# A change to a kernel

A Trainium2 kernel in Tile. Each change is traced through the code before it is run; then its result is given, and at the end why.

## The inputs

From the reference program:

~~~python
D_MODEL = 2048
BATCH = 1
SEQ = 512
DEPTH = 1
D_RWKV = D_MODEL // 2
D_POOL = D_MODEL - D_RWKV
HEAD_SIZE = 64
N_HEADS = D_RWKV // HEAD_SIZE
DECAY_LORA = 64
ICLR_LORA = 64
VRES_LORA = 32
POOL_WINDOWS = (2, 4, 8, 16)
N_POOL_GROUPS = len(POOL_WINDOWS)
POOL_GROUP_DIM = D_POOL // N_POOL_GROUPS
D_PLE = 256
N_SHIFT = 3 * D_RWKV + DECAY_LORA + ICLR_LORA
N_IN = N_SHIFT + D_RWKV + 2 * D_POOL
RMS_EPS = 1e-6
GN_EPS = 64e-5
KK_EPS = 1e-12
kernel_name = "hybrid_rwkv7_multiscale_pool_trunk"
_drawn_inputs = setup_inputs
def setup_inputs(seed: int = 0) -> dict:
    key = jax.random.key(seed)
    ks = jax.random.split(key, 24)
    f32 = jnp.float32
    nrm = lambda k, s, sc: jax.random.normal(k, s, f32) * sc
    L = DEPTH
    return {
        "x": nrm(ks[0], (BATCH, SEQ, D_MODEL), 1.0),
        "p": nrm(ks[1], (DEPTH, BATCH, SEQ, D_PLE), 1.0),
        "norm_g": 1.0 + nrm(ks[2], (L, D_MODEL), 0.02),
        "w_in": nrm(ks[3], (L, D_MODEL, N_IN), D_MODEL ** -0.5),
        "mu": jax.random.uniform(ks[4], (L, N_SHIFT), f32),
        "w0": jax.random.uniform(ks[5], (L, D_RWKV), f32, minval=-6.0, maxval=1.0),
        "w_up": nrm(ks[6], (L, DECAY_LORA, D_RWKV), 0.1 * DECAY_LORA ** -0.5),
        "a0": nrm(ks[7], (L, D_RWKV), 0.1),
        "a_up": nrm(ks[8], (L, ICLR_LORA, D_RWKV), 0.1 * ICLR_LORA ** -0.5),
        "v0": nrm(ks[9], (L - 1, D_RWKV), 0.1),
        "v_down": nrm(ks[10], (L - 1, D_RWKV, VRES_LORA), D_RWKV ** -0.5),
        "v_up": nrm(ks[11], (L - 1, VRES_LORA, D_RWKV), 0.5 * VRES_LORA ** -0.5),
        "k_k": 0.85 + nrm(ks[12], (L, D_RWKV), 0.02),
        "k_a": 1.0 + nrm(ks[13], (L, D_RWKV), 0.02),
        "r_k": nrm(ks[14], (L, N_HEADS, HEAD_SIZE), 0.1),
        "ln_w": 1.0 + nrm(ks[15], (L, D_RWKV), 0.02),
        "ln_b": nrm(ks[16], (L, D_RWKV), 0.01),
        "w_pool": nrm(ks[17], (L, N_POOL_GROUPS, POOL_GROUP_DIM, POOL_GROUP_DIM), POOL_GROUP_DIM ** -0.5),
        "pool_scale": 0.5 + nrm(ks[18], (L, D_POOL), 0.05),
        "w_out": nrm(ks[19], (L, D_MODEL, D_MODEL), D_MODEL ** -0.5),
        "w_ple": nrm(ks[20], (L, D_PLE, D_MODEL), D_PLE ** -0.5),
        "w_pg": nrm(ks[21], (L, D_MODEL, D_MODEL), D_MODEL ** -0.5),
        "b_pg": nrm(ks[22], (L, D_MODEL), 0.01),
        "final_g": 1.0 + nrm(ks[23], (D_MODEL,), 0.02),
    }
def setup_inputs(seed=0):
    import zlib
    import numpy as np
    out = dict(_drawn_inputs(seed))
    spreads = {}
    factors = {'norm_g': 3.573,
     'w_up': 52.104,
     'a0': 3.607,
     'a_up': 3.809,
     'k_k': 200.0,
     'k_a': 7.509,
     'ln_w': 64.0,
     'ln_b': 200.0,
     'pool_scale': 21.985,
     'b_pg': 200.0,
     'final_g': 23.773,
     'p': 8.0,
     'w_ple': 8.0,
     'w_pg': 8.0}
    for name, (base, spread) in spreads.items():
        noise = np.random.default_rng([zlib.crc32(name.encode()), seed]).standard_normal(out[name].shape)
        drawn = base * np.exp(spread * noise) if base else spread * noise
        out[name] = __import__('jax').numpy.asarray(drawn.astype(out[name].dtype))
    for name, factor in factors.items():
        out[name] = (out[name] * factor).astype(out[name].dtype)
    return out
~~~

## The kernel

This version passes the check below. Parts that the changes do not touch are left out, as marked.

~~~python
import math
from contextlib import ExitStack
import concourse.bass as bass
import concourse.tile as tile
from concourse import mybir
from concourse.masks import make_identity
from concourse._compat import with_exitstack
F32 = mybir.dt.float32
F32R = mybir.dt.float32r
I32 = mybir.dt.int32
AF = mybir.ActivationFunctionType
ALU = mybir.AluOpType
P = 128
T = 512
D = 2048
KT = D // P
NT = T // P
DR = 1024
NJ = DR // P
LORA = 64
C = 64
NCH = T // C
DPLE = 256
WINDOWS = (2, 4, 8, 16)
O_R, O_K, O_V, O_L, O_G = 0, DR, 2 * DR, 3 * DR, 3 * DR + 128
O_U, O_GP = O_G + DR, O_G + 2 * DR
KAPPA = math.exp(-0.5)
CK = 4
@with_exitstack
def trunk_kernel(ctx: ExitStack, tc: tile.TileContext, x, p, norm_g, w_in, mu, w0, w_up, a0, a_up,
                 k_k, k_a, r_k, ln_w, ln_b, w_pool, pool_scale, w_out, w_ple, w_pg, b_pg, final_g, out):
    nc = tc.nc
    PSUM = bass.MemoryType.PSUM
    x, p, w_in, w_out, w_ple, w_pg = x[0], p[0, 0], w_in[0], w_out[0], w_ple[0], w_pg[0]
    out = out[0]
    cst = ctx.enter_context(tc.tile_pool(name="cst", bufs=1))
    dram = ctx.enter_context(tc.tile_pool(name="dram", bufs=2, space=bass.MemoryType.DRAM))
    wp = ctx.enter_context(tc.tile_pool(name="wp", bufs=4))
    hp = ctx.enter_context(tc.tile_pool(name="hp", bufs=1))
    s2 = ctx.enter_context(ExitStack())
    psA = s2.enter_context(tc.tile_pool(name="psA", bufs=2, space=PSUM))
    psM = s2.enter_context(tc.tile_pool(name="psM", bufs=3, space=PSUM))
    sx = ctx.enter_context(ExitStack())
    xp = sx.enter_context(tc.tile_pool(name="xp", bufs=4))
    psX = sx.enter_context(tc.tile_pool(name="psX", bufs=3, space=PSUM))
    xs = []
    def load_x(tt, parts):
        xt = xp.tile([P, D], F32, name=f"xt{tt}", tag="xt")
        w_ = D // parts
        for i in range(parts):
            nc.sync.dma_start(out=xt[:, i * w_:(i + 1) * w_], in_=x[tt * P:(tt + 1) * P, i * w_:(i + 1) * w_])
        xs.append(xt)
    load_x(0, 4)
    ngr = xp.tile([KT, P], F32, name="ngr", bufs=1)
    nc.sync.dma_start(out=ngr, in_=norm_g[0].rearrange("(r c) -> r c", c=P))
    load_x(1, 4)
    epsr = cst.tile([P, 1], F32, name="epsr")
    nc.gpsimd.memset(epsr, 1e-6)
    warm = cst.tile([P, 1], F32, name="warm")
    nc.scalar.activation(warm, epsr, AF.Sqrt)
    ident = cst.tile([P, P], F32, name="ident")
    make_identity(nc, ident)
    def keep_if(ap, pattern, cmp, base, mult, fill=0.0):
        nc.gpsimd.affine_select(out=ap, in_=ap, pattern=pattern, compare_op=cmp, fill=fill,
                                base=base, channel_multiplier=mult)
    blkf = xp.tile([P, P], F32, name="blkf", bufs=1)
# ... lines 67 to 69 left out
    blk = cst.tile([P, P], F32R, name="blk")
    nc.vector.tensor_copy(blk, blkf)
    seg = cst.tile([P, T], F32, name="seg")
    nc.gpsimd.memset(seg, 1.0)
    nc.gpsimd.memset(seg.rearrange("p (c t) -> p c t", t=C)[:, :, 0:1], 0.0)
    msk = cst.tile([P, 3, C], F32, name="msk")
    nc.gpsimd.memset(msk, 1.0)
    for h in range(2):
        rows = slice(64 * h, 64 * h + 64)
        for i in range(3):
            keep_if(msk[rows, i, :], [[1, C]], ALU.is_ge, -(i % 2), -1)
    i32 = cst.tile([P, 8, 32], F32, name="i32")
# ... lines 82 to 92 left out
    prow = xp.tile([nr, P], F32, name="prow", bufs=1)
    prm = cst.tile([P, nr], F32, name="prm")
    ngc = cst.tile([P, KT], F32, name="ngc")
    dprm = cst.tile([P, 25 + 9 * 8], F32, name="dprm")
    def pc(n_, i):
        return prm[:, col[n_] + i:col[n_] + i + 1]
    def dp(o, i):
        return dprm[:, o + i:o + i + 1]
    hhi = hp.tile([P, KT, T], F32R, name="hhi", tag="ahi")
    hlo = hp.tile([P, KT, T], F32R, name="hlo", tag="alo")
    def wsplit(src, kt, n, nm):
        raw = wp.tile([P, kt, n], F32, name=f"raw_{nm}", tag="raw")
        nc.sync.dma_start(out=raw, in_=src)
        hi = wp.tile([P, kt, n], F32R, name=f"whi_{nm}", tag="whi")
        lo = wp.tile([P, kt, n], F32R, name=f"wlo_{nm}", tag="wlo")
        nc.scalar.copy(hi, raw)
        nc.vector.tensor_tensor(lo, raw, hi.bitcast(F32), ALU.subtract)
        return hi, lo
    def split(hi, lo, src):
        c_ = nc.scalar.copy(hi, src)
        nc.vector.tensor_tensor(lo, src, hi.bitcast(F32), ALU.subtract)
        return c_
    def rsqrt(y, v, t):
        nc.vector.tensor_scalar(y.bitcast(I32), v.bitcast(I32), -0.5, float(0x5F3759DF), ALU.mult, ALU.add)
        nc.vector.tensor_scalar(v, v, -0.5, None, ALU.mult)
        for _ in range(3):
            if v.shape[-1] * v.shape[1] == 1:
                nc.vector.scalar_tensor_tensor(t, y, v, y, ALU.mult, ALU.mult)
            else:
                nc.vector.tensor_tensor(t, y, v, ALU.mult)
                nc.vector.tensor_tensor(t, t, y, ALU.mult)
            nc.vector.scalar_tensor_tensor(y, t, 1.5, y, ALU.add, ALU.mult)
    pin = [False]
    def mm(*a, **k):
        i = nc.tensor.matmul(*a, **k)
        return tc.keep_in_program_order(i) if pin[0] else i
    def tr(*a):
        i = nc.tensor.transpose(*a)
        return tc.keep_in_program_order(i) if pin[0] else i
    def mm3(ps, wh, wl, xh, xl, first, last):
        mm(ps, wh, xh, start=first, stop=False)
        mm(ps, wh, xl, start=False, stop=False)
        return mm(ps, wl, xh, start=False, stop=last)
    plan, ready = [], {}
    def plan_cols(c0, nm):
        for c in range(KT // CK):
            plan.append((nm, c, w_in[c * CK * P:(c + 1) * CK * P, c0:c0 + P].rearrange("(k p) n -> p k n", p=P), CK, P))
    def chunk(nm, c, ahead=2):
        while (nm, c) not in ready or ahead > 0:
            if (nm, c) in ready:
                ahead -= 1
            if not plan:
                break
            n_, c_, src, kt, w_ = plan.pop(0)
            if (n_, c_) not in ready:
                ready[n_, c_] = wsplit(src, kt, w_, f"{n_}_{c_}")
        return ready.pop((nm, c))
    yd = dram.tile([KT, P, T], F32, name="yd", bufs=1)
    LORD = (2, "l", "l", "l", "l", 3)
# ... lines 152 to 154 left out
    EC = 512
# ... lines 156 to 164 left out
    pled = dram.tile([T, D], F32, name="pled", bufs=1)
    plan_cols(O_L, "l")
    for kind, nm, j in jobs:
# ... lines 168 to 171 left out
        elif kind == "e":
            for k in range(2):
                plan.append((f"e{j}_{k}", 0, w_ple[k * P:(k + 1) * P, j * EC:(j + 1) * EC].unsqueeze(1), 1, EC))
        else:
            g, i = j // 4, j % 2
# ... lines 177 to 182 left out
    for k in order[:4]:
        plan.append((f"o0_{k}", 0, w_out[k * P:(k + 1) * P, 0:EC].unsqueeze(1), 1, EC))
    lraw = []
    def load_l():
        n_, c_, src, kt, w_ = plan.pop(0)
        raw = wp.tile([P, kt, w_], F32, name=f"raw_{n_}_{c_}", tag="raw")
        nc.sync.dma_start(out=raw, in_=src)
        lraw.append(raw)
    for step in LORD:
# ... lines 192 to 195 left out
    for n_, src, r_ in names:
        flat = src[0].rearrange("h n -> (h n)") if n_ == "r_k" else src[0]
        nc.sync.dma_start(out=prow[col[n_]:col[n_] + r_, :], in_=flat.rearrange("(r c) -> r c", c=P))
    WPOS, SPOS = (5, 7, 9, 11), (5, 10)
    def stats(tt, parts=2):
        w_ = D // parts
        ss = xp.tile([P, parts], F32, name=f"ss{tt}", tag="ss")
        for i in range(parts):
            cs = slice(i * w_, (i + 1) * w_)
            junk = xp.tile([P, w_], F32, name=f"junk{tt}_{i}", tag=f"junk{i % 2}", bufs=2)
            if i % 2 == 0:
# ... lines 207 to 210 left out
        rs = xp.tile([P, 1], F32, name=f"rs{tt}", tag="rs")
        nc.vector.tensor_reduce(rs, ss, mybir.AxisListType.X, ALU.add)
        nc.scalar.activation(rs, rs, AF.Sqrt, bias=epsr, scale=1.0 / D)
        nc.vector.reciprocal(rs, rs)
        for i in range(4):
            cs = slice(i * D // 4, (i + 1) * D // 4)
            if i % 2 == 1:
                nc.scalar.activation(xs[tt][:, cs], xs[tt][:, cs], AF.Copy, scale=rs)
# ... lines 219 to 221 left out
    pt = psM.tile([P, T], F32, name="pt_prm", tag="m")
# ... lines 223 to 225 left out
    zl = psA.tile([P, T], F32, name="zl", tag="acc")
    def half(hf):
        return slice(256 * hf, 256 * hf + 256)
    def xt_half(hf, d):
        hc = half(hf)
        pt = (psM, psX)[d % 2].tile([P, T], F32, name=f"pt_h{hf}_{d}", tag="mx"[d % 2])
        for i in range(2):
            src = xs[2 * hf + i][:, d * P:(d + 1) * P]
            nc.tensor.transpose(pt[:, i * P:(i + 1) * P], src, ident)
        nc.scalar.activation(hhi[:, d, hc], pt[:, 0:256], AF.Copy, scale=ngc[:, d:d + 1])
        nc.vector.scalar_tensor_tensor(hlo[:, d, hc], pt[:, 0:256], ngc[:, d:d + 1], hhi[:, d, hc].bitcast(F32),
                                       ALU.mult, ALU.subtract)
    def z_half(hf, d):
        hc = half(hf)
        wh, wl = wl_[d // CK]
        mm3(zl[:, hc], wh[:, d % CK, :], wl[:, d % CK, :], hhi[:, d, hc], hlo[:, d, hc], d == 0, d == KT - 1)
    wl_ = []
    for d in range(KT):
        xt_half(0, d)
        if d in WPOS:
            c = len(wl_)
            wh = wp.tile([P, CK, P], F32R, name=f"whi_l_{c}", tag="whi")
            wl = wp.tile([P, CK, P], F32R, name=f"wlo_l_{c}", tag="wlo")
# ... lines 249 to 257 left out
    pt = psM.tile([P, T], F32, name="pt_prm", tag="m")
# ... lines 259 to 262 left out
    for g, win in enumerate(WINDOWS):
        t_ = cst.tile([P, win], F32, name=f"rc{g}")
        for i in range(win):
            nc.gpsimd.memset(t_[:, i:i + 1], win / min(i + 1, win))
        rc.append(t_)
    def derived(o, n_, cnt, m_, a_):
        nc.vector.tensor_scalar(dprm[:, o:o + cnt], prm[:, col[n_]:col[n_] + cnt], m_, a_, ALU.mult, ALU.add)
    derived(0, "mu", 25, -1.0, 1.0)
    derived(25, "a0", 8, 0.5, 0.0)
# ... lines 272 to 280 left out
    pp = spp.enter_context(tc.tile_pool(name="pp", bufs=2))
    s2a = ctx.enter_context(ExitStack())
    rw = s2a.enter_context(tc.tile_pool(name="rw", bufs=1))
    psS = s2a.enter_context(tc.tile_pool(name="psS", bufs=1, space=PSUM))
    psY = s2a.enter_context(tc.tile_pool(name="psY", bufs=2, space=PSUM))
    pin[0] = True
    wab = {}
    def load_ab(j):
        jc = slice(j * P, (j + 1) * P)
        w2 = []
        for nm, src in (("u", w_up), ("a", a_up)):
            raw = rw.tile([P, P], F32, name=f"{nm}r{j}", tag=f"l{nm}r")
            for h in range(2):
                nc.scalar.dma_start(out=raw[64 * h:64 * h + 64, :], in_=src[0, :, jc])
            w2.append((raw, rw.tile([P, P], F32R, name=f"{nm}s{j}", tag=f"l{nm}s")))
        wab[j] = w2
    load_ab(0)
    sbd = [rw.tile([P, P], F32, name=f"sbd{i}") for i in range(2)]
    zsp = [rw.tile([P, P], F32, name=f"zs{i}") for i in range(2)]
    uaz = [rw.tile([P, P], F32R, name=f"uaz{i}") for i in range(2)]
    nc.gpsimd.memset(uaz[0][64:128, :].bitcast(F32), 0.0)
    nc.gpsimd.memset(uaz[1][0:64, :].bitcast(F32), 0.0)
    for t_ in sbd + zsp:
        nc.gpsimd.memset(t_, 0.0)
    def shifted(ps, dst, mi):
        nc.scalar.activation(dst, ps, AF.Copy, scale=dp(0, mi))
        nc.vector.scalar_tensor_tensor(dst[:, 1:T], ps[:, 0:T - 1], pc("mu", mi), dst[:, 1:T], ALU.mult, ALU.add)
    def silu2(ps, dst):
        nc.scalar.activation(dst, ps, AF.Tanh, scale=0.5)
        nc.vector.scalar_tensor_tensor(dst, dst, 1.0, ps, ALU.add, ALU.mult)
    la = rw.tile([P, T], F32, name="la", tag="t", bufs=4)
    shifted(zl, la, 24)
    nc.scalar.activation(la[0:64, :], la[0:64, :], AF.Tanh)
    lal = rw.tile([P, T], F32R, name="lal")
    hh = []
    for nm, rows in (("u", slice(0, 64)), ("a", slice(64, 128))):
        dup = rw.tile([P, T], F32, name=f"dup_{nm}", tag="t", bufs=4)
        for h in range(2):
            nc.scalar.dma_start(out=dup[64 * h:64 * h + 64, :], in_=la[rows, :])
        t_ = rw.tile([P, T], F32R, name=f"{nm}hh")
        nc.scalar.copy(t_, dup)
        nc.vector.tensor_tensor(lal[rows, :], dup[rows, :], t_[rows, :].bitcast(F32), ALU.subtract)
        hh.append(t_)
    uhh, ahh = hh
    zt, dhl = {}, {}
    place = [0]
    def zcols(ps, nm):
        for c in range(KT // CK):
            wh, wl = chunk(nm, c)
            for k in range(CK):
                kk = c * CK + k
                mm3(ps, wh[:, k, :], wl[:, k, :], hhi[:, kk, :], hlo[:, kk, :], kk == 0, kk == KT - 1)
                place[0] = 3 * (kk + 1)
                yield 3
    def pool_unit(n):
        g, i = n // 4, n % 2
        win = WINDOWS[g]
        ps = psA.tile([P, T], F32, name=f"zb{n}", tag="acc")
        yield from zcols(ps, f"b{n}")
        if n % 4 < 2:
            u_ = pp.tile([P, T], F32, name=f"u{n}", tag="u")
            nc.scalar.copy(u_, ps)
            s_ = u_
            w_ = 1
            while w_ < win:
                n_ = pp.tile([P, T], F32, name=f"sw{n}_{w_}", tag="sw")
                nc.vector.tensor_tensor(n_[:, w_:T], s_[:, w_:T], s_[:, 0:T - w_], ALU.add)
                nc.vector.tensor_copy(n_[:, 0:w_], s_[:, 0:w_])
                s_, w_ = n_, 2 * w_
            nc.vector.tensor_tensor(s_[:, 0:win], s_[:, 0:win], rc[g], ALU.mult)
            nc.vector.scalar_tensor_tensor(u_, s_, 1.0 / win, u_, ALU.mult, ALU.subtract)
            if i == 0:
                dhl[g] = (pp.tile([P, 2, T], F32R, name=f"dh{g}", tag="dh", bufs=1),
                          pp.tile([P, 2, T], F32R, name=f"dl{g}", tag="dl", bufs=1))
            dh, dl = dhl[g]
            split(dh[:, i, :], dl[:, i, :], u_)
            return
        dh, dl = dhl[g]
        sgp = pp.tile([P, T], F32, name=f"sgp{n}", tag="sgp", bufs=1)
        silu2(ps, sgp)
        pq = psM.tile([P, T], F32, name=f"pp{n}", tag="m")
# ... lines 362 to 369 left out
    def embed_unit(ec):
        ws = [chunk(f"e{ec}_{k}", 0) for k in range(2)]
        for tt in range(NT):
            ts_ = slice(tt * P, (tt + 1) * P)
            pq = (psA, psM)[tt % 2].tile([P, EC], F32, name=f"pple{ec}_{tt}", tag=("acc", "m")[tt % 2])
            for k in range(2):
                wh, wl = ws[k]
                phi, plo = phl[k]
                mm(pq, phi[:, ts_], wh[:, 0, :], start=k == 0, stop=False)
                mm(pq, phi[:, ts_], wl[:, 0, :], start=False, stop=False)
                mm(pq, plo[:, ts_], wh[:, 0, :], start=False, stop=k == 1)
                if k == 0:
                    yield 3
            t_ = pp.tile([P, EC], F32, name=f"ple{ec}_{tt}", tag=("u", "sw")[tt % 2])
            nc.scalar.copy(t_, pq)
            nc.scalar.dma_start(out=pled[ts_, ec * EC:(ec + 1) * EC], in_=t_)
            yield 3
    def stream():
        for kind, nm, j in jobs:
# ... lines 389 to 394 left out
            if kind == "p":
                for k in range(2):
                    pt = psM.tile([P, T], F32, name=f"ppt{k}", tag="m")
                    for tt in range(NT):
                        tr(pt[:, tt * P:(tt + 1) * P], pn[0][:, tt, k * P:(k + 1) * P], ident)
                    a_ = rw.tile([P, T], F32R, name=f"phi{k}", tag=("sk", "sr")[k], bufs=2)
                    b_ = rw.tile([P, T], F32R, name=f"plo{k}", tag=("sv", "sg")[k], bufs=2)
# ... lines 402 to 405 left out
            ps = psA.tile([P, T], F32, name=f"z{nm}{j}", tag="acc")
            yield from zcols(ps, f"{nm}{j}")
            t_ = rw.tile([P, T], F32, name=f"s{nm}{j}", tag=f"s{nm}", bufs=2)
            if nm == "g":
                silu2(ps, t_)
            else:
                shifted(ps, t_, {"r": 0, "k": 8, "v": 16}[nm] + j)
            zt[nm, j] = t_
    big = stream()
    debt = [0]
    def pump(n):
        debt[0] += n
        while debt[0] > 0:
            c = next(big, None)
            if c is None:
                debt[0] = 0
                return
            debt[0] -= c
    def pump_to(n):
        debt[0] += n
        unit, half = sum(HC), HC[2]
        off = (place[0] + debt[0]) % unit
        debt[0] += min((-off, half - off, unit - off), key=abs)
        pump(0)
    def need(nm, j):
        while (nm, j) not in zt:
            if next(big, None) is None:
                assert (nm, j) in zt
        return zt[nm, j]
    pws, kks, late = {}, {}, [None]
    H1, H2, H3, H4, H5, HE = 6, 12, 20, 8, 13, 32
    def decay_and_rate(j):
        (ur, us), (ar_, as_) = wab.pop(j)
        for raw, st, z_, lo, hi in ((ur, us, uaz[0], slice(64, 128), slice(0, 64)),
                                    (ar_, as_, uaz[1], slice(0, 64), slice(64, 128))):
            nc.scalar.copy(st, raw)
            nc.scalar.copy(z_[hi, :], raw[hi, :])
            nc.vector.tensor_tensor(st[lo, :], raw[lo, :], st[lo, :].bitcast(F32), ALU.subtract)
        ps = psM.tile([P, T], F32, name=f"pu{j}", tag="m")
        mm(ps, us, uhh, start=True, stop=False)
        mm(ps, uaz[0], lal, start=False, stop=True)
        sig = rw.tile([P, T], F32, name=f"sig{j}", tag="t", bufs=4)
        nc.scalar.activation(sig, ps, AF.Tanh, scale=0.5, bias=dp(81, j))
        nc.vector.tensor_scalar(sig, sig, 0.5, 0.5, ALU.mult, ALU.add)
        nc.vector.tensor_tensor_scan(sig, seg, sig, 0.0, ALU.mult, ALU.add)
        pw = rw.tile([P, NCH, C + 1], F32, name=f"pw{j}", tag="pw", bufs=2)
        ipw = rw.tile([P, NCH, C], F32, name=f"ipw{j}", tag="ipw")
        nc.gpsimd.memset(pw[:, :, 0:1], 1.0)
        sig3 = sig.rearrange("p (c t) -> p c t", t=C)
        nc.scalar.activation(pw[:, :, 1:C + 1], sig3, AF.Exp, scale=-KAPPA)
        nc.scalar.activation(ipw, sig3, AF.Exp, scale=KAPPA)
        ps = psM.tile([P, T], F32, name=f"pa{j}", tag="m")
        mm(ps, as_, ahh, start=True, stop=False)
        mm(ps, uaz[1], lal, start=False, stop=True)
        tha = rw.tile([P, T], F32, name=f"tha{j}", tag="tha")
        nc.scalar.activation(tha, ps, AF.Tanh, scale=0.5, bias=dp(25, j))
        pws[j] = (pw, ipw, tha)
    st_ = {}
    def prepare_key(j):
        k_ = need("k", j)
        kk = rw.tile([P, T], F32, name=f"kk{j}", tag="kk")
        nc.scalar.activation(kk, k_, AF.Square, scale=pc("k_k", j))
        kqh = rw.tile([P, T], F32R, name=f"kqh{j}", tag="t", bufs=4)
        kql = rw.tile([P, T], F32R, name=f"kql{j}", tag="t", bufs=4)
        split(kqh, kql, kk)
        kks[j] = (kk, kqh, kql)
    def norm_key(j):
        kk, kqh, kql = kks[j]
        ps = psM.tile([P, T], F32, name=f"pss{j}", tag="m")
        mm(ps, blk, kqh, start=True, stop=False)
        mm(ps, blk, kql, start=False, stop=True)
        late[0] = nc.vector.tensor_scalar(kk, ps, 1e-24, None, ALU.max)
    def scale_key(j):
        k_, kk = need("k", j), kks[j][0]
        nc.vector.reciprocal(kk, kk)
        nc.vector.scalar_tensor_tensor(kk, k_, pc("k_k", j), kk, ALU.mult, ALU.mult)
        kks[j] = kk
    def prepare(j):
# ... lines 484 to 488 left out
        ar = rw.tile([P, NCH // 2, 4, C], F32, name=f"ar{j}", tag="ar", bufs=2)
        bk = rw.tile([P, NCH // 2, 4, C], F32, name=f"bk{j}", tag="bk")
# ... lines 491 to 493 left out
        kp = rw.tile([P, T], F32, name=f"kp{j}", tag="kp")
        nc.vector.tensor_scalar(kp, tha, dp(33, j), dp(41, j), ALU.mult, ALU.add)
        nc.vector.tensor_tensor(kp, kp, k_, ALU.mult)
        nc.vector.tensor_scalar(tha, tha, 0.5, 0.5, ALU.mult, ALU.add)
        nc.vector.tensor_tensor(ar[:, :, 0::3, :], r_.rearrange("p (q c t) -> p q c t", c=2, t=C),
                                pw4[:, :, :, 1:C + 1], ALU.mult)
        nc.vector.tensor_tensor(bk[:, :, 0::3, :], kp.rearrange("p (q c t) -> p q c t", c=2, t=C), i4, ALU.mult)
        nc.vector.scalar_tensor_tensor(kp, r_, dp(49, j), kp, ALU.mult, ALU.mult)
        kph = rw.tile([P, T], F32R, name=f"kph{j}", tag="t", bufs=4)
        kpl = rw.tile([P, T], F32R, name=f"kpl{j}", tag="t", bufs=4)
# ... lines 504 to 509 left out
    def scores(j):
        ar, bk, v_ = (st_[j][n_] for n_ in ("ar", "bk", "v_"))
        kph, kpl = st_[j].pop("kp")
        ps = psM.tile([P, T], F32, name=f"pbo{j}", tag="m")
        mm(ps, blk, kph, start=True, stop=False)
        mm(ps, blk, kpl, start=False, stop=True)
        bv = rw.tile([P, T], F32, name=f"bv{j}", tag="bv", bufs=2)
        nc.vector.tensor_tensor(bv, ps, v_, ALU.mult)
        mt = rw.tile([P, 2, 8, 2, C], F32, name=f"mt{j}", tag="mt", bufs=2)
        pm = [[psM.tile([P, T], F32, name=f"pm{j}_{par}0", tag="m"),
               psY.tile([P, T], F32, name=f"pm{j}_{par}1", tag="y")] for par in range(2)]
        for par in range(2):
            for q in range(4):
                for h in range(2):
                    rows = slice(64 * h, 64 * h + 64)
                    mm(pm[par][h][:, q * P:(q + 1) * P], bk[rows, q, 2 * par:2 * par + 2, :],
                       ar[rows, q, 2 * par:2 * par + 2, :], start=True, stop=True)
        for par in range(2):
            for h in range(2):
                nc.vector.tensor_tensor(mt[:, par, h::2, :, :],
                                        pm[par][h].rearrange("p (u a t) -> p u a t", u=4, a=2),
                                        msk[:, par:par + 2, :].unsqueeze(1).to_broadcast([P, 4, 2, C]), ALU.mult)
        nd = dram.tile([2, 2, 8, 32, 32], F32, name=f"nd{j}", tag="nd")
        for par in range(2):
            pb = 64 * (1 - par)
            for b in range(2):
                rows = slice(pb + 32 * b, pb + 32 * b + 32)
                nc.sync.dma_start(out=nd[par, b].rearrange("u r c -> r u c"),
                                  in_=mt[rows, par, :, 1 - par, 32 * b:32 * b + 32])
        nb = []
        for i in range(2):
            t_ = rw.tile([P, 16, 32], F32, name=f"n32{j}_{i}", tag=("kk", "kp")[i])
            nc.sync.dma_start(out=t_, in_=nd[:, :, :, 16 * i:16 * i + 16, :].rearrange(
                "a b u r c -> (a b u) r c").unsqueeze(0).to_broadcast([4, 32, 16, 32]))
            nb.append(t_)
        st_[j].update(mt=mt, nb=nb, bv=bv)
    def invert(j):
        nb = st_[j].pop("nb")
        xw = rw.tile([P, 8, 32], F32, name=f"xw{j}", tag="xw")
        tm = rw.tile([P, 8, 32], F32, name=f"tm{j}", tag="tm")
        for s in range(31):
            n_, w_ = s // 4 + 1, 31 - s
            xin = i32 if s == 0 else xw
            nc.vector.tensor_tensor(tm[:, 0:n_, 0:w_], xin[:, 0:n_, s:s + 1].to_broadcast([P, n_, w_]),
                                    nb[s // 16][:, s % 16:s % 16 + 1, s + 1:32].to_broadcast([P, n_, w_]), ALU.mult)
            if s == 0:
                nc.gpsimd.tensor_copy(xw, i32)
            nc.vector.tensor_tensor(xw[:, 0:n_, s + 1:32], xw[:, 0:n_, s + 1:32], tm[:, 0:n_, 0:w_], ALU.add)
            yield
        xd = dram.tile([2, 2, 8, 8, 4, 32], F32, name=f"xd{j}", tag="xd")
        for q in range(4):
            nc.sync.dma_start(out=xd[:, :, :, :, q, :].rearrange("a b u i c -> (a b u) i c"),
                              in_=xw[32 * q:32 * q + 32])
        x1 = rw.tile([P, 8, C], F32, name=f"x1{j}", tag="x1", bufs=2)
        nc.gpsimd.memset(x1, 0.0)
        for par in range(2):
            pb = 64 * (1 - par)
            for b in range(2):
                nc.sync.dma_start(out=x1[pb + 32 * b:pb + 32 * b + 32, :, 32 * b:32 * b + 32],
                                  in_=xd[par, b].rearrange("u i q c -> (i q) u c"))
        st_[j]["x1"] = x1
    def gather(j):
        d = st_[j]
        bk, v_, mt = d.pop("bk"), d.pop("v_"), d["mt"]
        if j + 1 < NJ:
            prepare_key(j + 1)
            decay_and_rate(j + 1)
        uv = rw.tile([P, NCH, P], F32, name=f"uv{j}", tag="uv")
        ps = psM.tile([P, T], F32, name=f"pv{j}", tag="m")
        for tt in range(NT):
            tr(ps[:, tt * P:(tt + 1) * P], v_[:, tt * P:(tt + 1) * P], ident)
        pv = ps.rearrange("p (t c) -> p t c", c=P)
        nc.scalar.copy(uv[0:64, 0::2, :], pv[0:64])
        nc.scalar.copy(uv[64:128, 1::2, :], pv[64:128])
        bkn = rw.tile([P, NCH, P], F32, name=f"bkn{j}", tag="bkn")
        for hf in range(2):
            ps = psM.tile([P, T], F32, name=f"pbk{j}_{hf}", tag="m")
            for i in range(4):
                ch = 4 * hf + i
                tr(ps[:, i * P:(i + 1) * P], bk[:, ch // 2, 2 * (ch % 2):2 * (ch % 2) + 2, :], ident)
            nc.scalar.copy(bkn[:, 4 * hf:4 * hf + 4, :], ps.rearrange("p (c n) -> p c n", n=P))
        pump(H4)
        ps = psM.tile([P, 8, C], F32, name=f"pmv{j}", tag="m")
        for u in range(8):
            for par in range(2):
                pb, kb = 64 * (1 - par), 64 * par
                h = u % 2
                mm(ps[pb:pb + 64, u, :], mt[kb:kb + 64, par, u, 1 - par, :],
                   uv[kb:kb + 64, 2 * (u // 2) + par, 64 * h:64 * h + 64], start=True, stop=True)
        mv = rw.tile([P, 4, P], F32, name=f"mv{j}", tag="mv")
        nc.scalar.copy(zsp[0][64:128, :].rearrange("p (h t) -> p h t", h=2), ps[64:128, 0:2, :])
        nc.scalar.copy(mv.rearrange("p q (h t) -> p (q h) t", h=2), ps)
        d.update(uv=uv, bkn=bkn, mv=mv)
        if j + 1 < NJ:
            norm_key(j + 1)
# ... lines 605 to 607 left out
        pump(HX)
        x1 = d["x1"]
        def units(fn):
            for u in range(8):
                for par in range(2):
                    fn(u, par, 64 * (1 - par))
        y1 = rw.tile([P, 8, 32], F32, name=f"y1{j}", tag="tm")
        with tc.issue_after(late[0].ins):
            for pb in (0, 64):
                yt = nc.vector.transpose(y1[pb:pb + 32], x1[pb:pb + 32, :, 0:32])
        if j + 1 < NJ:
            with tc.issue_after(yt.ins):
                scale_key(j + 1)
        ps3 = psM.tile([P, 8, 32], F32, name=f"pq2{j}", tag="m")
        units(lambda u, par, pb: mm(ps3[pb + 32:pb + 64, u, :],
                                                  mt[pb:pb + 32, par, u, 1 - par, 32:64],
                                                  y1[pb:pb + 32, u, :], start=True, stop=True,
                                                  tile_position=(pb, pb + 32)))
        q2t = rw.tile([P, 8, 32], F32, name=f"q2{j}", tag="xw")
        for pb in (0, 64):
            nc.scalar.copy(q2t[pb + 32:pb + 64], ps3[pb + 32:pb + 64])
        pump(H1)
        ps4 = psM.tile([P, 8, 32], F32, name=f"px2{j}", tag="m")
        units(lambda u, par, pb: mm(ps4[pb:pb + 32, u, :], q2t[pb + 32:pb + 64, u, :],
                                                  x1[pb + 32:pb + 64, u, 32:64], start=True, stop=True,
                                                  tile_position=(pb + 32, pb)))
        for pb in (0, 64):
            nc.scalar.copy(x1[pb:pb + 32, :, 32:64], ps4[pb:pb + 32])
        pump(H1)
    def recur(j, work, between):
        d = st_.pop(j)
        pw, ar, mt, bv, uv, bkn, mv, x1 = (d[n_] for n_ in ("pw", "ar", "mt", "bv", "uv", "bkn", "mv", "x1"))
        hop = [0]
        HC1, HC2, HC3 = HC
        lead = [None]
        def step():
            hop[0] += 1
            if hop[0] > HS:
                with tc.issue_after(lead[0].ins):
                    for _ in range(HN):
                        next(work, None)
        ysb = rw.tile([P, NT, P], F32, name=f"ysb{j}", tag="t", bufs=4)
        py = None
        for ch in range(NCH):
            par, q = ch % 2, ch // 2
            pb = 64 * (1 - par)
            cur, nxt = sbd[ch % 2], sbd[(ch + 1) % 2]
            pcc = pw[:, ch, C:C + 1]
            sl = slice((ch % 4) * P, (ch % 4 + 1) * P)
            if ch % 4 == 0:
                py = psY.tile([P, T], F32, name=f"py{j}_{ch}", tag="y")
            zs = zsp[par]
            if ch > 0:
                mm(py[:, sl], ar[:, q, 2 * par:2 * par + 2, :], cur, start=ch in (1, 4), stop=True,
                                 skip_group_check=True)
                with tc.high_priority(offset=HP):
                    lead[0] = nc.vector.tensor_tensor(zs[pb:pb + 64], py[pb:pb + 64, sl], mv[pb:pb + 64, q, :],
                                                      ALU.add)
                step()
                pump(HC1)
            psu = psS.tile([P, T], F32, name=f"pu{j}_{ch}", tag="s")
            mm(psu[:, 0:P], x1[:, 2 * q:2 * q + 2, :], zs, start=True, stop=True)
            for h in range(2):
                hc = slice(64 * h, 64 * h + 64)
                with tc.high_priority(offset=HP):
                    nc.scalar.copy(uv[pb:pb + 64, ch, hc], psu[hc, hc])
            step()
            pump(HC2)
            if ch < NCH - 1:
                pss = psS.tile([P, T], F32, name=f"ps{j}_{ch}", tag="s")
                mm(pss[:, 0:P], bkn[:, ch, :], uv[:, ch, :], start=True, stop=True)
                for h in range(2):
                    hc = slice(64 * h, 64 * h + 64)
                    with tc.high_priority(offset=HP):
                        if ch == 0:
                            lead[0] = nc.vector.tensor_scalar(nxt[hc, hc], pss[hc, hc], pcc[hc], None, ALU.mult)
                        else:
                            lead[0] = nc.vector.scalar_tensor_tensor(nxt[hc, hc], pss[hc, hc], pcc[hc], s0p[hc, :],
                                                                     ALU.mult, ALU.add)
                s0p = rw.tile([P, C], F32, name=f"s0p{j}_{ch}", tag="s0p", bufs=2)
                pcn = pw[:, ch + 1, C:C + 1]
                if ch < NCH - 2:
                    for h in range(2):
                        hc = slice(64 * h, 64 * h + 64)
                        nc.gpsimd.tensor_scalar(s0p[hc, :], nxt[hc, hc], pcn[hc], None, ALU.mult)
            if ch % 4 == 3:
                for qq in range(2):
                    for h in range(2):
                        for pr in range(2):
                            c_ = ch - 3 + 2 * qq + pr
                            yr = slice(64 * pr, 64 * pr + 64)
                            o_ = (2 * qq + pr) * P + 64 * h
                            mm(py[yr, o_:o_ + 64], mt[:, pr, 2 * (c_ // 2) + h, pr, :],
                                             uv[:, c_, 64 * h:64 * h + 64], start=False, stop=True,
                                             skip_group_check=True)
                py4 = py.rearrange("p (s c) -> p s c", c=P)
                for pr in range(2):
                    yr = slice(64 * pr, 64 * pr + 64)
                    nc.scalar.copy(ysb[yr, q - 1:q + 1, :], py4[yr, pr::2, :])
            step()
            if ch == 0:
                between()
            else:
# ... lines 711 to 713 left out
        st = rw.tile([P, 8, 6], F32, name=f"st{j}", tag="st")
        mvr = rw.tile([P, 8, 2], F32, name=f"mvr{j}", tag="mvr")
# ... lines 716 to 720 left out
        rs8 = rw.tile([P, 8, 1], F32, name=f"rs8{j}", tag="rs8")
        ve8 = rw.tile([P, 8, 1], F32, name=f"ve8{j}", tag="ve8")
        nc.vector.tensor_scalar(ve8, mvr[:, :, 1:2], 64e-5, None, ALU.add)
        nt8 = rw.tile([P, 8, 1], F32, name=f"nt8{j}", tag="nt8")
        rsqrt(rs8, ve8, nt8)
# ... lines 726 to 728 left out
        def finish():
            sg = need("g", j)
            ps = psM.tile([P, T], F32, name=f"pyt{j}", tag="m")
            for tt in range(NT):
                tr(ps[:, tt * P:(tt + 1) * P], ysb[:, tt, :], ident)
            yo = rw.tile([P, T], F32, name=f"yo{j}", tag="t", bufs=4)
            nc.scalar.activation(yo, ps, AF.Identity, scale=dp(57, j), bias=dp(65, j))
            nc.vector.tensor_tensor(yo, yo, bv, ALU.add)
            nc.vector.tensor_tensor(yo, yo, sg, ALU.mult)
            nc.scalar.dma_start(out=yd[j], in_=yo)
        pending.append(finish)
    HC, HT, HX = (6, 9, 9), 130, 13
    HS, HN = 9, 3
    HP = 1000
# ... lines 743 to 757 left out
    for j in range(NJ):
        def between():
            pump(H3 if j + 1 < NJ else HC[2])
            if j + 1 < NJ:
                scores(j + 1)
                pump_to(H2)
        if j + 1 == NJ:
            pn.append(rw.tile([P, NT, DPLE], F32, name="pn", tag="ar", bufs=2))
# ... lines 766 to 776 left out
    psB = ctx.enter_context(tc.tile_pool(name="psB", bufs=3, space=PSUM))
    lp = ctx.enter_context(tc.tile_pool(name="lp", bufs=1))
    sy = ctx.enter_context(ExitStack())
    ymp = sy.enter_context(tc.tile_pool(name="ymp", bufs=1))
    yhi = ymp.tile([P, KT, T], F32R, name="yhi")
    ylo = ymp.tile([P, KT, T], F32R, name="ylo")
    AHEAD = 6
    def load_y(k):
        t_ = ymp.tile([P, T], F32, name=f"yin{k}", tag="yin", bufs=AHEAD)
        nc.scalar.dma_start(out=t_, in_=yd[k])
        split(yhi[:, k, :], ylo[:, k, :], t_)
    for k in order[:AHEAD]:
        load_y(k)
    pump(10 ** 6)
    pin[0] = False
    x2hi = hp.tile([P, KT, T], F32R, name="x2hi", tag="ahi")
    x2lo = hp.tile([P, KT, T], F32R, name="x2lo", tag="alo")
    x2d = dram.tile([T, D], F32, name="x2d", bufs=1)
    KEEP = 8
    TP = 40
    nacc = [0]
    def acc_tile(nm):
        nacc[0] += 1
        pool, tag = (psB, "accb") if nacc[0] % 5 in (1, 2, 3) else (psA, "acc")
        return pool.tile([P, EC], F32, name=nm, tag=tag)
    def proj(w, hi_, lo_, ec, nm, ks=range(KT), tts=range(NT), keep=None, aside=None):
# ... lines 803 to 806 left out
        for i, k in enumerate(ks):
            src = w[k * P:(k + 1) * P, ec * EC:(ec + 1) * EC].unsqueeze(1)
            if nm == "o" and ec == 0 and i + AHEAD < KT:
                load_y(ks[i + AHEAD])
# ... lines 811 to 816 left out
            else:
                raw = wp.tile([P, 1, EC], F32, name=f"raw_{nm}{ec}_{k}", tag="raw")
                nc.sync.dma_start(out=raw, in_=src)
                own = i < KT - 4
                wh = (kp_ if own else wp).tile([P, 1, EC], F32R, name=f"whk{k}", tag=f"whk{k}" if own else "whi")
                wl = (kp_ if own else wp).tile([P, 1, EC], F32R, name=f"wlk{k}", tag=f"wlk{k}" if own else "wlo")
# ... lines 823 to 825 left out
            for tt in tts:
                ts_ = slice(tt * P, (tt + 1) * P)
                parts = acc[tt] if keep is not None else [acc[tt]]
                hw = EC // len(parts)
                for h, a_ in enumerate(parts):
                    hc = slice(h * hw, h * hw + hw)
                    e_ = mm3(a_, hi_[:, k, ts_], lo_[:, k, ts_], wh[:, 0, hc], wl[:, 0, hc], i == 0, i == KT - 1)
            if aside is not None and i == 2:
# ... lines 834 to 839 left out
    def recall(ec, pool):
        ples[ec] = []
        for tt in range(NT):
            t_ = pool.tile([P, EC], F32, name=f"pler{ec}_{tt}", tag="ple", bufs=4)
            nc.scalar.dma_start(out=t_, in_=pled[tt * P:(tt + 1) * P, ec * EC:(ec + 1) * EC])
            ples[ec].append(t_)
    for ec in range(D // EC):
# ... lines 847 to 849 left out
        for tt in range(NT):
            rows = slice(tt * P, (tt + 1) * P)
            t_ = pp.tile([P, EC], F32, name=f"x2_{ec}_{tt}", tag=("u", "sw")[tt // 2])
# ... lines 853 to 856 left out
        def turn(ec=ec, x2=x2):
            for i in range(EC // P):
                pt = psM.tile([P, T], F32, name=f"px2_{ec}_{i}", tag="m")
                for tt in range(NT):
                    nc.tensor.transpose(pt[:, tt * P:(tt + 1) * P], x2[tt][:, i * P:(i + 1) * P], ident)
                hi = split(x2hi[:, 4 * ec + i, :], x2lo[:, 4 * ec + i, :], pt)
            return hi
# ... lines 864 to 866 left out
    with tc.tile_pool(name="fp", bufs=2) as fp, tc.tile_pool(name="kp_", bufs=1) as kp_:
        x3 = [fp.tile([P, D], F32, name=f"x3_{tt}", bufs=1) for tt in range(NT)]
        ssq = [fp.tile([P, D // EC + 1], F32, name=f"ssq{tt}", bufs=1) for tt in range(NT)]
        LAST = D // EC - 1
        kept = {}
        def vectors(ec):
            es = slice(ec * EC, (ec + 1) * EC)
            bB = fp.tile([P, EC], F32, name=f"bB{ec}", tag="bB")
            nc.scalar.dma_start(out=bB, in_=b_pg[0:1, es].to_broadcast([P, EC]))
            gB = fp.tile([P, EC], F32, name=f"gB{ec}", tag="gB")
            nc.scalar.dma_start(out=gB, in_=final_g[es].unsqueeze(0).to_broadcast([P, EC]))
            return bB, gB
        sq = [None]
        def behind(i, of):
            tc.add_manual_dep(i.ins, of.ins.name, mybir.DependencyInfo(mybir.DependencyClass.NoSync,
                                                                       mybir.DependencyReason.DATA))
        def gate(acc, ec, tt, cs, part):
# ... lines 884 to 887 left out
            if ec == LAST:
                gt = lp.tile([P, w_], F32, name=f"gt{ec}_{tt}_{part}", tag="ple", bufs=4)
            else:
                gt = fp.tile([P, w_], F32, name=f"gt{ec}_{tt}_{part}", tag="gt")
# ... lines 892 to 908 left out
        def root(tt, parts, meanwhile=None):
            rs = fp.tile([P, 1], F32, name=f"frs{tt}", tag="frs")
# ... lines 911 to 937 left out
        def fetch(ec, tt):
            x2_ = fp.tile([P, EC], F32, name=f"x2r{ec}_{tt}", tag="x2r", bufs=4)
            nc.scalar.dma_start(out=x2_, in_=x2d[tt * P:(tt + 1) * P, ec * EC:(ec + 1) * EC])
            pre[tt] = (x2_, ple[tt])
# ... lines 942 to 987 left out
_INS = ["x", "p", "norm_g", "w_in", "mu", "w0", "w_up", "a0", "a_up", "k_k", "k_a", "r_k", "ln_w", "ln_b",
        "w_pool", "pool_scale", "w_out", "w_ple", "w_pg", "b_pg", "final_g"]
def kernel(**inputs):
# ... lines 991 to 995 left out
    for name in _INS:
        a = _np.ascontiguousarray(inputs[name])
        arrays[f"in_{name}_dram"] = a
        args.append(nc.dram_tensor(f"in_{name}_dram", a.shape, mybir.dt.from_np(a.dtype), kind="ExternalInput").ap())
    args.append(nc.dram_tensor("out_dram", (1, T, D), F32, kind="ExternalOutput").ap())
# ... lines 1001 to 1005 left out
~~~

## The check

Each version is built for the chip and then run in the instruction-level simulator with its race detector on. The run must end, and the outputs must be finite and agree with the reference within bounds. A version can fail by a data race, a semaphore race, a deadlock, NaN or inf, wrong values, a read of memory that it has not written, or a refusal by the build. The simulator fills memory that was never written with NaN and refuses most reads of bytes that still belong to an earlier tile. Tile gives a tile its slot at its first write; tiles of one tag take their slots in the order in which the code first writes them, while other ready work may be reordered; a deadlock over slots is found when the kernel is built. The race detector takes semaphore waits and drains, with what follows from them, as order. Queue order serves between TensorE's matmuls and transposes, except in the row-tile case below; on another engine it does not order a compute instruction's write after an earlier compute instruction's read, whatever the distance. It also counts as data races, when nothing orders them, two engines on one PSUM bank and 32-partition quadrant, reads included; two matmuls from different row tiles of one tiling mode into one bank and quadrant; and two Pool instructions in which different Q7 cores both read or both write the same 16 partitions, the cores being counted from each operand's start partition. A wait on an engine's compute instruction covers its earlier compute instructions. Most reads of SBUF or PSUM bytes last written under another tensor's name are refused, padding included.

## Change 1, to the kernel above

~~~diff
--- before.py
+++ after.py
@@ -296,12 +296,15 @@
         wab[j] = w2
     load_ab(0)
     sbd = [rw.tile([P, P], F32, name=f"sbd{i}") for i in range(2)]
-    zsp = [rw.tile([P, P], F32, name=f"zs{i}") for i in range(2)]
+    zsp = [rw.tile([P, C], F32, name=f"zs{i}") for i in range(2)]
+    xdg = rw.tile([P, NCH, P], F32, name="xdg")
     uaz = [rw.tile([P, P], F32R, name=f"uaz{i}") for i in range(2)]
     nc.gpsimd.memset(uaz[0][64:128, :].bitcast(F32), 0.0)
     nc.gpsimd.memset(uaz[1][0:64, :].bitcast(F32), 0.0)
-    for t_ in sbd + zsp:
+    for t_ in sbd + [xdg]:
         nc.gpsimd.memset(t_, 0.0)
+    def side(par, h):
+        return 64 * (1 - (par ^ h))
     def shifted(ps, dst, mi):
         nc.scalar.activation(dst, ps, AF.Copy, scale=dp(0, mi))
         nc.vector.scalar_tensor_tensor(dst[:, 1:T], ps[:, 0:T - 1], pc("mu", mi), dst[:, 1:T], ALU.mult, ALU.add)
@@ -526,21 +529,22 @@
                        ar[rows, q, 2 * par:2 * par + 2, :], start=True, stop=True)
         for par in range(2):
             for h in range(2):
-                nc.vector.tensor_tensor(mt[:, par, h::2, :, :],
+                nc.vector.tensor_tensor(mt[:, par ^ h, par::2, :, :],
                                         pm[par][h].rearrange("p (u a t) -> p u a t", u=4, a=2),
                                         msk[:, par:par + 2, :].unsqueeze(1).to_broadcast([P, 4, 2, C]), ALU.mult)
-        nd = dram.tile([2, 2, 8, 32, 32], F32, name=f"nd{j}", tag="nd")
+        nd = dram.tile([2, 16, 32, 32], F32, name=f"nd{j}", tag="nd")
         for par in range(2):
             pb = 64 * (1 - par)
             for b in range(2):
                 rows = slice(pb + 32 * b, pb + 32 * b + 32)
-                nc.sync.dma_start(out=nd[par, b].rearrange("u r c -> r u c"),
-                                  in_=mt[rows, par, :, 1 - par, 32 * b:32 * b + 32])
+                nc.sync.dma_start(out=nd[b, par::2].rearrange("u r c -> r u c"),
+                                  in_=mt.rearrange("p e u a t -> p (e u) a t")[rows, par::2, 1 - par,
+                                                                               32 * b:32 * b + 32])
         nb = []
         for i in range(2):
             t_ = rw.tile([P, 16, 32], F32, name=f"n32{j}_{i}", tag=("kk", "kp")[i])
-            nc.sync.dma_start(out=t_, in_=nd[:, :, :, 16 * i:16 * i + 16, :].rearrange(
-                "a b u r c -> (a b u) r c").unsqueeze(0).to_broadcast([4, 32, 16, 32]))
+            nc.sync.dma_start(out=t_, in_=nd[:, :, 16 * i:16 * i + 16, :].rearrange(
+                "b u r c -> (b u) r c").unsqueeze(0).to_broadcast([4, 32, 16, 32]))
             nb.append(t_)
         st_[j].update(mt=mt, nb=nb, bv=bv)
     def invert(j):
@@ -560,13 +564,11 @@
         for q in range(4):
             nc.sync.dma_start(out=xd[:, :, :, :, q, :].rearrange("a b u i c -> (a b u) i c"),
                               in_=xw[32 * q:32 * q + 32])
-        x1 = rw.tile([P, 8, C], F32, name=f"x1{j}", tag="x1", bufs=2)
-        nc.gpsimd.memset(x1, 0.0)
-        for par in range(2):
-            pb = 64 * (1 - par)
+        x1 = xdg
+        for e in range(2):
             for b in range(2):
-                nc.sync.dma_start(out=x1[pb + 32 * b:pb + 32 * b + 32, :, 32 * b:32 * b + 32],
-                                  in_=xd[par, b].rearrange("u i q c -> (i q) u c"))
+                rc_ = slice(64 * (1 - e) + 32 * b, 64 * (1 - e) + 32 * b + 32)
+                nc.sync.dma_start(out=x1[rc_, :, rc_], in_=xd[b, e].rearrange("u i q c -> (i q) u c"))
         st_[j]["x1"] = x1
     def gather(j):
         d = st_[j]
@@ -592,12 +594,12 @@
         ps = psM.tile([P, 8, C], F32, name=f"pmv{j}", tag="m")
         for u in range(8):
             for par in range(2):
-                pb, kb = 64 * (1 - par), 64 * par
-                h = u % 2
-                mm(ps[pb:pb + 64, u, :], mt[kb:kb + 64, par, u, 1 - par, :],
+                pb, kb, h = 64 * (1 - par), 64 * par, u % 2
+                mm(ps[pb:pb + 64, u, :], mt[kb:kb + 64, par ^ h, 2 * (u // 2) + par, 1 - par, :],
                    uv[kb:kb + 64, 2 * (u // 2) + par, 64 * h:64 * h + 64], start=True, stop=True)
         mv = rw.tile([P, 4, P], F32, name=f"mv{j}", tag="mv")
-        nc.scalar.copy(zsp[0][64:128, :].rearrange("p (h t) -> p h t", h=2), ps[64:128, 0:2, :])
+        for h in range(2):
+            nc.scalar.copy(zsp[0][side(0, h):side(0, h) + 64, :], ps[64:128, h, :])
         nc.scalar.copy(mv.rearrange("p q (h t) -> p (q h) t", h=2), ps)
         d.update(uv=uv, bkn=bkn, mv=mv)
         if j + 1 < NJ:
@@ -608,31 +610,34 @@
         pump(HX)
         x1 = d["x1"]
         def units(fn):
-            for u in range(8):
-                for par in range(2):
-                    fn(u, par, 64 * (1 - par))
+            for ch in range(NCH):
+                for h in range(2):
+                    fn(ch, 2 * (ch // 2) + h, ch % 2, h, 64 * (1 - ch % 2), side(ch % 2, h))
         y1 = rw.tile([P, 8, 32], F32, name=f"y1{j}", tag="tm")
         with tc.issue_after(late[0].ins):
-            for pb in (0, 64):
-                yt = nc.vector.transpose(y1[pb:pb + 32], x1[pb:pb + 32, :, 0:32])
+            for par in range(2):
+                pb = 64 * (1 - par)
+                for h in range(2):
+                    sd = side(par, h)
+                    yt = nc.vector.transpose(y1[pb:pb + 32, h::2, :], x1[sd:sd + 32, par::2, sd:sd + 32])
         if j + 1 < NJ:
             with tc.issue_after(yt.ins):
                 scale_key(j + 1)
         ps3 = psM.tile([P, 8, 32], F32, name=f"pq2{j}", tag="m")
-        units(lambda u, par, pb: mm(ps3[pb + 32:pb + 64, u, :],
-                                                  mt[pb:pb + 32, par, u, 1 - par, 32:64],
-                                                  y1[pb:pb + 32, u, :], start=True, stop=True,
-                                                  tile_position=(pb, pb + 32)))
+        units(lambda ch, u, par, h, pb, sd: mm(ps3[sd + 32:sd + 64, ch, :],
+                                               mt[pb:pb + 32, par ^ h, ch, 1 - par, 32:64],
+                                               y1[pb:pb + 32, u, :], start=True, stop=True,
+                                               tile_position=(pb, sd + 32)))
         q2t = rw.tile([P, 8, 32], F32, name=f"q2{j}", tag="xw")
         for pb in (0, 64):
             nc.scalar.copy(q2t[pb + 32:pb + 64], ps3[pb + 32:pb + 64])
         pump(H1)
         ps4 = psM.tile([P, 8, 32], F32, name=f"px2{j}", tag="m")
-        units(lambda u, par, pb: mm(ps4[pb:pb + 32, u, :], q2t[pb + 32:pb + 64, u, :],
-                                                  x1[pb + 32:pb + 64, u, 32:64], start=True, stop=True,
-                                                  tile_position=(pb + 32, pb)))
+        units(lambda ch, u, par, h, pb, sd: mm(ps4[sd:sd + 32, ch, :], q2t[sd + 32:sd + 64, ch, :],
+                                               x1[sd + 32:sd + 64, ch, sd + 32:sd + 64], start=True, stop=True,
+                                               tile_position=(sd + 32, sd)))
         for pb in (0, 64):
-            nc.scalar.copy(x1[pb:pb + 32, :, 32:64], ps4[pb:pb + 32])
+            nc.scalar.copy(x1[pb:pb + 32, :, pb + 32:pb + 64], ps4[pb:pb + 32])
         pump(H1)
     def recur(j, work, between):
         d = st_.pop(j)
@@ -660,17 +665,19 @@
             if ch > 0:
                 mm(py[:, sl], ar[:, q, 2 * par:2 * par + 2, :], cur, start=ch in (1, 4), stop=True,
                                  skip_group_check=True)
-                with tc.high_priority(offset=HP):
-                    lead[0] = nc.vector.tensor_tensor(zs[pb:pb + 64], py[pb:pb + 64, sl], mv[pb:pb + 64, q, :],
-                                                      ALU.add)
+                for h in range(2):
+                    sd, hc = side(par, h), slice(64 * h, 64 * h + 64)
+                    with tc.high_priority(offset=HP):
+                        lead[0] = nc.vector.tensor_tensor(zs[sd:sd + 64], py[pb:pb + 64, sl][:, hc],
+                                                          mv[pb:pb + 64, q, hc], ALU.add)
                 step()
                 pump(HC1)
             psu = psS.tile([P, T], F32, name=f"pu{j}_{ch}", tag="s")
-            mm(psu[:, 0:P], x1[:, 2 * q:2 * q + 2, :], zs, start=True, stop=True)
+            mm(psu[:, 0:C], x1[:, ch, :], zs, start=True, stop=True)
             for h in range(2):
-                hc = slice(64 * h, 64 * h + 64)
+                sd, hc = side(par, h), slice(64 * h, 64 * h + 64)
                 with tc.high_priority(offset=HP):
-                    nc.scalar.copy(uv[pb:pb + 64, ch, hc], psu[hc, hc])
+                    nc.scalar.copy(uv[pb:pb + 64, ch, hc], psu[sd:sd + 64, 0:C])
             step()
             pump(HC2)
             if ch < NCH - 1:
@@ -697,7 +704,7 @@
                             c_ = ch - 3 + 2 * qq + pr
                             yr = slice(64 * pr, 64 * pr + 64)
                             o_ = (2 * qq + pr) * P + 64 * h
-                            mm(py[yr, o_:o_ + 64], mt[:, pr, 2 * (c_ // 2) + h, pr, :],
+                            mm(py[yr, o_:o_ + 64], mt[:, pr ^ h, c_, pr, :],
                                              uv[:, c_, 64 * h:64 * h + 64], start=False, stop=True,
                                              skip_group_check=True)
                 py4 = py.rearrange("p (s c) -> p s c", c=P)
~~~

### Trace

1. The hunks, in order.
   - `zsp` becomes two `[P, C]` tiles. A new single tile `xdg` `[P, 8, 128]` is zeroed on Pool, the `zsp` memset goes, and `side(par, h)` is added.
   - `scores`: `mt` is re-indexed from `[par, 2q+h]` to `[par ^ h, 2q+par]`. `nd` becomes `[2, 16, 32, 32]`, and its stores and the broadcast loads follow.
   - `invert`: the two-slot `x1` tile and its memset are replaced by `x1 = xdg`, with four diagonal-block loads.
   - `gather`, `pmv`: the new `mt` index, and two ACT copies into `zsp[0]`.
   - `gather`, `units`: four DVE transposes, `ps3` matmuls with `tile_position=(pb, sd + 32)`, `ps4` with `(sd + 32, sd)`, and a moved copy into `x1`.
   - `recur`: two half-width adds into `zs`, one `psu[:, 0:C]` matmul with `x1[:, ch, :]`, copies from `psu[sd:sd + 64, 0:C]`, and the new `mt` index in the `py` matmuls.

2. Does every `mt` reader agree with the writer? `mt[:, par ^ h, par::2]` receives `pm[par][h]`, whose four blocks are q. So entry (e, ch) holds par = ch % 2, h = par ^ e, q = ch // 2.
   - For ch=5, h=0: par=1, e=1, q=2. `pmv` at u=4, par=1 reads `mt[.., 1, 5, ..]`.
   - The `py` matmul with `pr ^ h, c_` reads the same entry. The indices agree.

3. Does the DRAM round trip keep its order? `(e u)` merges with strides 8·2·C and 2·C. Since 8 is even, `par::2` of the 16 selects exactly the entries with ch % 2 = par: eight for each parity, shape `[32, 8, 32]` on both sides.
   - Across both values of b and par, all 32 entries of `nd` are written before the broadcast loads.
   - After them the `xw` partition is 32·q + 16·b + 8·e + ch, and `xd[b, e]` is read in the same sense.
   - The destination is row block 64(1−e)+32b with the same column block, which is `side` for e = par ^ h. This closes.

4. Are the new operands written before use and legal?
   - `zsp[0]` has sides 64 (h=0) and 0 (h=1), both filled by the two ACT copies. `zsp[1]` has both sides filled by the two adds of ch=1. All 128 rows of the stationary-side partner are therefore finite, although the memset is gone.
   - Each add reads one PSUM tensor and one SBUF tensor, so it stays within the limit of one PSUM input on VectorE.
   - `xdg` is zeroed whole, and only its two diagonal 64×64 blocks are rewritten, so the off-diagonal zeros last.
   - The copy into `x1[pb:pb + 32, :, pb + 32:pb + 64]` lands inside the right block.

5. Do the transposes feed `ps3` correctly? For par=0, h=1: pb=64, sd=0. `y1[64:96, 1::2]` is taken from `x1[0:32, 0::2, 0:32]`, four 32×32 blocks on each side. The matmul for ch=0, h=1 reads `mt[64:96, 1, 0, 1, 32:64]` and `y1[64:96, 1, :]`. Both operands lie on partitions 64–95, which matches row tile 64. The arithmetic holds.

6. Which row tile reaches which PSUM quadrant in `ps3`? It is `psM.tile([P, 8, 32], F32)`, 8·32·4 = 1024 bytes per partition, so all of it lies in one 2 KiB bank. Before the change the position was `(pb, pb + 32)`: quadrant 96–127 came only from row tile 64, and quadrant 32–63 only from row tile 0. After the change `units` issues:
   - ch=0, h=0: par=0, pb=64, sd=64, position (64, 96).
   - ch=0, h=1: pb=64, sd=0, position (64, 32).
   - ch=1, h=0: par=1, pb=0, sd=0, position (0, 32).
   - ch=1, h=1: pb=0, sd=64, position (0, 96).
   
   The pattern repeats up to ch=6 and 7. The second and third matmuls both write partitions 32–63 of that bank, from row tiles 64 and 0 of the 32×32 mode. The first and fourth do so on 96–127.

7. Does anything order those pairs? All sixteen are adjacent TensorE instructions with no other engine's result between them. They read only `mt` and `y1`, which are complete before the group. `mm` calls `tc.keep_in_program_order`, which fixes issue order and adds no wait on completion.
   - The Trainium skill's PSUM page says that different row tiles may not access one PSUM bank at the same time, that software must synchronise them, and that such pairs raise the collision error or give wrong sums.
   - Tile leaves two TensorE instructions to queue order, and the check's own rule excludes queue order across row tiles.
   - Different columns (`ch` 0 against 1) do not help, because the conflict is counted by bank and quadrant. This is a race on every schedule, first met in `gather(0)`.

8. Do the other matmul groups have the same fault?
   - `ps4` uses (sd+32, sd): quadrant 0 comes only from row 32, and quadrant 64 only from row 96.
   - `pmv` ties kb and pb together through par, so each quadrant has one row tile.
   - `scores` gives each h its own tile and therefore its own bank.
   - The `psu` and `py` matmuls contract over all 128 rows.
   
   Only `ps3` is exposed.

9. Is one `xdg` slot enough where `x1` had two? In `recur`, hops are 2 for ch=0 and 3 for each later ch, so ch=6 holds hops 18, 19 and 20. Work starts at hop 10 with HN=3, so the 32nd `next` falls at hop 20.
   - If `work` is `invert(j + 1)`, its tail then overwrites the diagonal blocks before ch=7 reads `x1[:, 7, :]`, and finite wrong values follow.
   - The calls that pass `work` are left out, so this second fault is probable, not settled. It would come later than `ps3` in any case.

10. Space: `xdg` takes 4096 bytes per partition, replacing two `x1` slots of 2048 each, and `zsp` shrinks by 512 in total. SBUF use does not grow.

11. Weighing: the `ps3` conflict is certain on printed lines and comes in the first `gather`. The possible overwrite of `xdg` during `recur` ranks second. The forecast is a data race between matmuls of row tiles 0 and 64 in one PSUM bank and quadrant.

Verdict before the run: it fails with a data race (chance of passing: 4 in 100).

### Result

The version failed with a data race.

~~~text
PsumBankConflict: PSUM bank conflict (core 0): PE WRITE(pq20_1577) and the earlier PE WRITE(pq20_1577) both use PSUM bank 4, partitions 32-63, and nothing orders them: the earlier instruction is PE instruction #567 and engine PE is only synchronized with PE instructions through #538. PSUM collision: two Tensor Engine matmuls from different row tiles (stationary operands at SBUF partitions 64 and 0, tiling mode 32x32) write the same PSUM bank quadrant (partitions 32-63 and 32-63) without ordering. The PE array runs different row tiles of one tiling mode concurrently; on trn2 this is NRT error 1004 (PSUM_COLLISION) at 4 or more fp32 columns per matmul and silently wrong sums at 1-2 columns.
Prior Instruction I-1579 :  PE Matmult wait:S[DVE_49]>=210 out=[dt.float32@pq20_1577_set+8192:[[256, 32], [1, 32]]] in=[dt.float32@y10_1570_set+16416:[[256, 32], [1, 32]], dt.float32@mt0_1014_set+132192:[[2048, 32], [1, 32]]] start_tensor_calc=True stop_tensor_calc=True tile_size=(32, 32) tile_position=(64, 32) 
Current Instruction I-1580 :  PE Matmult wait:S[DVE_49]>=211 out=[dt.float32@pq20_1577_set+8224:[[256, 32], [1, 32]]] in=[dt.float32@y10_1570_set:[[256, 32], [1, 32]], dt.float32@mt0_1014_set+1184:[[2048, 32], [1, 32]]] start_tensor_calc=True stop_tensor_calc=True tile_size=(32, 32) tile_position=(0, 32) 
~~~

## Trying a fix

Steps 6 and 7 found this fault: `pq20_1577` is `ps3` of `gather(0)`, and I-1579 and I-1580 are its `(64, 32)` and `(0, 32)` matmuls on partitions 32-63 of bank 4. Step 9's likely overwrite of `xdg` is mended too.

~~~diff
--- before.py
+++ after.py
@@ -565,13 +565,13 @@
             nc.sync.dma_start(out=xd[:, :, :, :, q, :].rearrange("a b u i c -> (a b u) i c"),
                               in_=xw[32 * q:32 * q + 32])
-        x1 = xdg
+        st_[j].update(x1=xdg, xd=xd)
+    def gather(j):
+        d = st_[j]
+        bk, v_, mt = d.pop("bk"), d.pop("v_"), d["mt"]
+        xd = d.pop("xd")
         for e in range(2):
             for b in range(2):
                 rc_ = slice(64 * (1 - e) + 32 * b, 64 * (1 - e) + 32 * b + 32)
-                nc.sync.dma_start(out=x1[rc_, :, rc_], in_=xd[b, e].rearrange("u i q c -> (i q) u c"))
-        st_[j]["x1"] = x1
-    def gather(j):
-        d = st_[j]
-        bk, v_, mt = d.pop("bk"), d.pop("v_"), d["mt"]
+                nc.sync.dma_start(out=xdg[rc_, :, rc_], in_=xd[b, e].rearrange("u i q c -> (i q) u c"))
         if j + 1 < NJ:
             prepare_key(j + 1)
@@ -624,12 +624,13 @@
             with tc.issue_after(yt.ins):
                 scale_key(j + 1)
-        ps3 = psM.tile([P, 8, 32], F32, name=f"pq2{j}", tag="m")
-        units(lambda ch, u, par, h, pb, sd: mm(ps3[sd + 32:sd + 64, ch, :],
+        ps3 = [psM.tile([P, 8, 32], F32, name=f"pq2{j}_{par}", tag="m") for par in range(2)]
+        units(lambda ch, u, par, h, pb, sd: mm(ps3[par][sd + 32:sd + 64, ch, :],
                                                mt[pb:pb + 32, par ^ h, ch, 1 - par, 32:64],
                                                y1[pb:pb + 32, u, :], start=True, stop=True,
                                                tile_position=(pb, sd + 32)))
         q2t = rw.tile([P, 8, 32], F32, name=f"q2{j}", tag="xw")
-        for pb in (0, 64):
-            nc.scalar.copy(q2t[pb + 32:pb + 64], ps3[pb + 32:pb + 64])
+        for par in range(2):
+            for pb in (0, 64):
+                nc.scalar.copy(q2t[pb + 32:pb + 64, par::2, :], ps3[par][pb + 32:pb + 64, par::2, :])
         pump(H1)
         ps4 = psM.tile([P, 8, 32], F32, name=f"px2{j}", tag="m")
~~~

Each `ps3` bank now receives one row tile, and the four copies read only the written columns. Two live `psM` tiles match the demand of `scores`, so three slots should suffice even with one held by `stream`. Loading `xdg` in `gather(j)`, which must follow `recur(j - 1)` because it rewrites `uv` and `zsp[0]`, protects ch=7. SBUF space is unchanged. Remaining risk lies in the re-indexing and in left-out callers. Chance of passing: 80 in 100.

The patched version passed the check.

The run confirms that with `ps3` split by `par` the race is gone; the patched version was not run on a chip. The split cures it and keeps the change, at the price of a second live `psM` tile. Moving the `xdg` loads into `gather` guesses at left-out callers of `recur`, and no run tested it alone: neither its need nor step 9's overwrite is proven. It gives up any loading of `xdg` during `recur`.

## Why change 1 failed

The deciding rule, on the Trainium skill's PSUM page and in the message: row tiles of one tiling mode may not write one bank quadrant unordered. Before the change the position `(pb, pb + 32)` tied each quadrant to one row tile, which protected these lines.

A chip would be harmed: each matmul writes 32 fp32 columns, and the skill page measured error 1004 from 4 columns up.

The trace in hindsight. The forecast was right. Step 6 decided it with the two positions, and step 7 gave the missing order.

Step 7 is false in "no other engine's result between them" and in `y1` being "complete before the group": I-1579 waits for `DVE_49>=210` and I-1580 for `>=211`, so a VectorE result is awaited between them. It does not order the two matmuls, so the finding stands.

Step 9's count holds (32nd `next` at hop 20), but its fault rested on left-out callers of `recur`. The failing run stopped before `recur`, and the patched version loads `xdg` in `gather`, so neither run shows whether the overwrite was real. The first and fourth matmuls, on partitions 96-127, are likely a second pair; no run reported it, and the patched version separates it too.

To carry over. When a change re-maps the output partitions of small TensorE matmuls, list (row tile, output quadrant, bank) for every trip: if one bank quadrant is reached from two row tiles of one tiling mode, neither queue order nor a wait on another engine's unrelated result makes it safe.
